# A change to a kernel

A Trainium2 kernel in Tile for eight cores. Each change is traced through the code before it is run; then its result is given, and at the end why.

## The inputs

From the reference program:

~~~python
D_MODEL = 2048
BATCH = 1
SEQ = 256
DEPTH = 1
CHUNK = 64
EPS = 1e-6
M_HEADS = 8
M_QK_DIM = 128
M_V_DIM = D_MODEL // M_HEADS
M_CONV = 4
M_QK = M_HEADS * M_QK_DIM
M_V = M_HEADS * M_V_DIM
A_HEADS = 32
A_KV_HEADS = 4
A_HEAD_DIM = D_MODEL // A_HEADS
A_Q = A_HEADS * A_HEAD_DIM
A_KV = A_KV_HEADS * A_HEAD_DIM
WINDOW = 128
WINDOW_CHUNKS = WINDOW // CHUNK
P_HEADS = 8
P_KEYS = 128
P_EXPERTS = P_KEYS * P_KEYS
P_TOPK = 16
P_QDIM = 256
P_HALF = P_QDIM // 2
P_TOKEN_BLOCK = 128
IN_SPLITS = (M_QK, M_QK, M_V, M_V, M_HEADS, M_HEADS, A_Q, A_KV, A_KV, D_MODEL, D_MODEL)
N_IN = M_QK * 2 + M_V * 2 + M_HEADS * 2 + A_Q + A_KV * 2 + D_MODEL * 2
kernel_name = "hybrid_mlstm_swa_sink_peer_block"
_drawn_inputs = setup_float32
def setup_float32(seed: int = 0) -> dict:
    key = jax.random.key(0)
    ks = jax.random.split(key, 20)
    f32 = jnp.float32
    L = DEPTH
    def nrm(k, shape, scale):
        return jax.random.normal(k, shape, f32) * scale
    return {
        'x': jax.random.normal(ks[0], (BATCH, SEQ, D_MODEL), f32),
        'norm1_w': 1.0 + nrm(ks[1], (L, D_MODEL), 0.02),
        'w_in': nrm(ks[2], (L, D_MODEL, N_IN), D_MODEL ** -0.5),
        'conv_w': nrm(ks[3], (L, M_CONV, 2 * M_QK), M_CONV ** -0.5),
        'b_igate': nrm(ks[4], (L, M_HEADS), 0.1),
        'b_fgate': 3.0 + 3.0 * jax.random.uniform(ks[5], (L, M_HEADS), f32),
        'mlstm_norm_w': 1.0 + nrm(ks[6], (L, M_V_DIM), 0.02),
        'q_norm_w': 1.0 + nrm(ks[7], (L, A_HEAD_DIM), 0.02),
        'k_norm_w': 1.0 + nrm(ks[8], (L, A_HEAD_DIM), 0.02),
        'sinks': nrm(ks[9], (L, A_HEADS), 0.5),
        'w_proj_m': nrm(ks[10], (L, M_V, D_MODEL), M_V ** -0.5),
        'w_proj_a': nrm(ks[11], (L, A_Q, D_MODEL), A_Q ** -0.5),
        'w_out': nrm(ks[12], (L, D_MODEL, D_MODEL), D_MODEL ** -0.5),
        'norm2_w': 1.0 + nrm(ks[13], (L, D_MODEL), 0.02),
        'w_peer_q': nrm(ks[14], (L, D_MODEL, P_HEADS * P_QDIM), D_MODEL ** -0.5),
        'sub_keys': nrm(ks[15], (L, 2, P_KEYS, P_HALF), P_HALF ** -0.5),
        'expert_u': nrm(ks[16], (L, P_EXPERTS, D_MODEL), D_MODEL ** -0.5),
        'expert_v': nrm(ks[17], (L, P_EXPERTS, D_MODEL), P_HEADS ** -0.5),
    }
def setup_float32(seed=0):
    import zlib
    import numpy as np
    out = dict(_drawn_inputs(seed))
    spreads = {}
    factors = {'b_igate': 64.0,
     'mlstm_norm_w': 10.242,
     'q_norm_w': 8.0,
     'k_norm_w': 7.537,
     'sinks': 8.0,
     'norm2_w': 8.895}
    for name, (base, spread) in spreads.items():
        noise = np.random.default_rng([zlib.crc32(name.encode()), seed]).standard_normal(out[name].shape)
        drawn = base * np.exp(spread * noise) if base else spread * noise
        out[name] = __import__('jax').numpy.asarray(drawn.astype(out[name].dtype))
    for name, factor in factors.items():
        out[name] = (out[name] * factor).astype(out[name].dtype)
    return out
def setup_inputs():
    return {k: jnp.asarray(v).astype(jnp.bfloat16) for k, v in setup_float32(0).items()}
~~~

## The kernel

This version passes the check below. Parts that the changes do not touch are left out, as marked.

~~~python
from contextlib import ExitStack
from concourse import mybir
import concourse.bass as bass
ACT = mybir.ActivationFunctionType
ALU = mybir.AluOpType
AX = mybir.AxisListType
BF = mybir.dt.bfloat16
HF = mybir.dt.float16
F32 = mybir.dt.float32
U16 = mybir.dt.uint16
GROUPS = [list(range(8))]
EPS = 1e-6
KB = 1024
# ... lines 14 to 25 left out
def kernel(tc, ins, outs):
    nc = tc.nc
    V, A, PE, PL, SP = nc.vector, nc.scalar, nc.tensor, nc.gpsimd, nc.sync
    out = outs[0]
    es = ExitStack()
    big = es.enter_context(tc.sbuf_pool(name="big", bufs=1))
    cst = es.enter_context(tc.sbuf_pool(name="cst", bufs=1))
    ptr = es.enter_context(tc.psum_pool(name="ptr", bufs=2))
# ... lines 34 to 40 stand in the diff
            n *= d
        n *= 4 if dt == F32 else 2
        n = (n + 31) // 32 * 32
        o = cur[zone]
        cur[zone] = o + n
        return big.tile(shape, dt, name=name, offset=o)
    def mm(name="mm", shape=(128, 512), dt=F32):
        return pmm.tile(list(shape), dt, name=name, tag="mm")
    def trt(shape, name="tr", dt=HF):
        return ptr.tile(list(shape), dt, name=name, tag="tr")
    ET = mybir.EngineType
    SYNC = mybir.DependencyInfo(mybir.DependencyClass.Sync, mybir.DependencyReason.DATA)
    def after(inst, dep):
        tc.add_manual_dep(getattr(inst, "ins", inst), getattr(dep, "ins", dep).name, SYNC, reason="load order")
        return inst
    pid = nc.partition_id()
    es.enter_context(tc.manual_schedule(engines={ET.PE, ET.Activation, ET.DVE, ET.SP, ET.Pool}))
    uT = [at([128, 8, 4, 32, 2], BF, 4 * j, f"uT{j}") for j in range(16)]
    us = {}
    wqk = at([128, 16, 256], BF, 64, "wqk")
    wvm = at([128, 16, 256], BF, 72, "wvm")
    wom = at([128, 16, 256], BF, 80, "wom")
    wqa = at([128, 16, 256], BF, 88, "wqa")
    wkv = at([128, 16, 128], BF, 96, "wkv")
# ... lines 65 to 75 stand in the diff
    onesf = cst.tile([128, 128], F32, name="onesf")
    tri = scr([128, 128], F32, "tri")
    mbig = scr([128, 128], BF, "mbig")
    io2 = cst.tile([128, 128, 2], HF, name="io2")
    io16 = cst.tile([128, 16], HF, name="io16")
    epst = cst.tile([128, 1], F32, name="epst")
    stg = scr([16, 128], BF, "stg")
    stgb = scr([16, 128], BF, "stgb")
    smol = cst.tile([128, 6], BF, name="smol")
    skn = scr([128, 2, 128], BF, "skn")
    zer = scr([128, 128], BF, "zer")
    V.memset(ident[:], 0.0)
    V.memset(zer[:], 0.0)
    V.memset(stgb[:], 0.0)
    V.memset(epst[:], EPS)
    V.memset(onesf[:], 1.0)
    V.memset(mbig[:], 0.0)
    xin = ins["x"][0].rearrange("(b p) d -> p b d", p=128)
    win = ins["w_in"][0].rearrange("(k p) c -> p k c", p=128)
# ... lines 95 to 104 stand in the diff
                        in_=us[j][:, 4 * h:4 * h + 4, :].bitcast(F32).rearrange("p g (b x) -> p g b x", x=32))
    SP.dma_start(out=xt[:, 0, :], in_=xin[:, 0, :])
    SP.dma_start(out=xt[:, 1, :], in_=xin[:, 1, :])
    A.preload_act_table_set("natural_log_exp_and_others")
    A.dma_start(out=stg[:], in_=ins["norm1_w"][0].rearrange("(k p) -> k p", p=128))
    A.dma_start(out=stgb[4:12, :], in_=ins["conv_w"][0].rearrange("j (a c) -> j a c", a=2)[:, :, bass.ds(pid * 128, 128)])
    A.dma_start(out=stgb[12:13, 0:64], in_=ins["q_norm_w"][0:1, :])
    A.dma_start(out=stgb[13:14, 0:64], in_=ins["k_norm_w"][0:1, :])
    PL.affine_select(out=ident[:], in_=ident[:], pattern=[[-1, 128]], compare_op=ALU.not_equal, fill=1.0, base=0, channel_multiplier=1)
    PL.dma_start(out=smol[:, 0:1], in_=ins["b_igate"][0].partition_broadcast(128))
    PL.dma_start(out=smol[:, 1:2], in_=ins["b_fgate"][0].partition_broadcast(128))
    PL.dma_start(out=smol[:, 2:6], in_=ins["sinks"][0].partition_broadcast(128))
# ... lines 117 to 124 stand in the diff
    SP.dma_start(out=wqk[:, :, 0:128], in_=win[:, :, bass.ds(pid * 128, 128)])
    SP.dma_start(out=wqk[:, :, 128:256], in_=win[:, :, bass.ds(pid * 128 + 1024, 128)])
    SP.dma_start(out=wvm[:], in_=win[:, :, bass.ds(pid * 256 + 2048, 256)])
    SP.dma_start(out=wom[:], in_=win[:, :, bass.ds(pid * 256 + 4096, 256)])
    SP.dma_start(out=wg[1][:], in_=win[:, :, bass.ds(pid * 256 + 10768, 256)])
    SP.dma_start(out=wg[0][:], in_=win[:, :, bass.ds(pid * 256 + 8720, 256)])
# ... lines 131 to 137 stand in the diff
    PL.affine_select(out=mbig[:], in_=mbig[:], pattern=[[1, 128]], compare_op=ALU.is_ge, fill=1e30, base=0, channel_multiplier=-1)
    PL.iota(io2[:], pattern=[[1, 128], [0, 2]], base=0, channel_multiplier=0, allow_small_or_imprecise_dtypes=True)
    PL.iota(io16[:], pattern=[[1, 16]], base=0, channel_multiplier=0, allow_small_or_imprecise_dtypes=True)
    dmy = cst.tile([128, 8], F32, name="dmy")
    ss = cst.tile([128, 2, 2], F32, name="ss")
# ... lines 143 to 181 stand in the diff
        for k in range(16):
            PE.matmul(o, lhsT=xnT[:, k, lo:lo + n], rhs=w[:, k, :], start=(k == 0), stop=(k == 15))
    def trn(o, w, c0):
        for k in range(16):
            PE.matmul(o, lhsT=w[:, k, c0:c0 + 128], rhs=xnT[:, k, :], start=(k == 0), stop=(k == 15))
    class Exchange:
        def __init__(self, *dsts):
# ... lines 189 to 225 stand in the diff
    PE.matmul(Fp[:, 1:2], lhsT=tri[:], rhs=lf[:, 1:2], start=False, stop=True)
    Fs = cst.tile([128, 2], F32, name="Fs")
# ... lines 228 to 237 stand in the diff
    vt2 = trt([128, 16], "vt2", BF)
    PE.transpose(vt2[:], stgb[:], ident[0:16, 0:16])
    V.tensor_copy(vec[:, 16:32], vt2[:])
    n2p = trt([128, 2, 2], "n2p", BF)
    for m in range(2):
        PE.transpose(n2p[:, m, 0:1], n2row[:].rearrange("o (q m) -> o m q", m=2)[:, m, :], ident[0:1, 0:1])
    V.tensor_copy(vec[:, 16:18], n2p[:, :, 0])
    kqs = cst.tile([64, 1], F32, name="kqs")
    V.scalar_tensor_tensor(out=kqs[:], in0=vec[0:64, 28:29], scalar=0.125, in1=vec[0:64, 29:30], op0=ALU.mult, op1=ALU.mult)
    mln = cst.tile([128, 2], F32, name="mln")
    V.tensor_scalar(out=mln[:], in0=vec[:, 18:20], scalar1=0.5, scalar2=None, op0=ALU.mult)
    cdg = at([128, 8, 128], BF, 176.5, "cdg")
    for j in range(8):
        V.tensor_scalar(out=cdg[:, j, :], in0=ident[:], scalar1=vec[:, 20 + 2 * (j % 4) + j // 4:21 + 2 * (j % 4) + j // 4], scalar2=None, op0=ALU.mult)
# ... lines 252 to 258 stand in the diff
    mrow = scr([1, 256], F32, "mrow")
    V.tensor_tensor_scan(out=mrow[:], data0=arow[:], data1=arow[:], initial=0.0, op0=ALU.max, op1=ALU.max)
    kn = scr([128, 2, 64], HF, "kn")
    for b in range(2):
        V.tensor_scalar(out=kn[:, b, :], in0=kv[:, b * 128:b * 128 + 64], scalar1=n10[:, 8 + b:9 + b], scalar2=None, op0=ALU.mult)
# ... lines 264 to 273 stand in the diff
    PE.matmul(Mb[:, 128:256], lhsT=onesf[0:1, :], rhs=mrow[:, 128:256], start=True, stop=True)
    PE.matmul(Mb[:, 256:384], lhsT=onesf[0:1, :], rhs=mrow[:, 128:256], start=True, stop=False)
    PE.matmul(Mb[:, 256:384], lhsT=ident[:], rhs=mbig[:], start=False, stop=True)
    for b in range(2):
        PE.matmul(Mb[:, 384 + b:385 + b], lhsT=mrow[:, b * 128:b * 128 + 128], rhs=onesf[0:1, 0:1], start=True, stop=True)
    kt = trt([64, 256], "kt")
    for b in range(2):
        PE.transpose(kt[:, b * 128:b * 128 + 128], kn[:, b, :], idh[:])
    kTa = scr([64, 256], HF, "kTa")
    V.tensor_scalar(out=kTa[:], in0=kt[:], scalar1=kqs[:], scalar2=None, op0=ALU.mult)
    qt = trt([64, 4, 256], "qt")
    for h in range(4):
        for b in range(2):
            PE.transpose(qt[:, h, b * 128:b * 128 + 128], qn[:, b * 4 + h, :], idh[:])
    qTa = scr([64, 4, 256], HF, "qTa")
    V.tensor_copy(qTa[:], qt[:])
    flo = cst.tile([128, 2], F32, name="flo")
    V.scalar_tensor_tensor(out=flo[:], in0=Mb[:, 384:386], scalar=-1.0, in1=Fs[:], op0=ALU.mult, op1=ALU.subtract)
    V.tensor_scalar(out=flo[:], in0=flo[:], scalar1=20.0, scalar2=None, op0=ALU.min)
    A.activation(flo[:], flo[:], ACT.Exp)
# ... lines 294 to 303 stand in the diff
        L = Lp[:].rearrange("p (h s) -> p h s", h=4)
        for h in range(4):
            if b == 0:
                PE.matmul(L[:, h, :], lhsT=qTa[:, h, 0:128], rhs=kTa[:, 0:128], start=True, stop=True)
            else:
                PE.matmul(L[0:64, h, :], lhsT=qTa[:, h, 128:192], rhs=kTa[:, 64:192], start=True, stop=True)
# ... lines 310 to 312 left out
        mx = scr([128, 4], F32, f"mx{b}")
        V.tensor_reduce(out=mx[:], in_=L, axis=AX.X, op=ALU.max)
        V.tensor_tensor(out=mx[:], in0=mx[:], in1=smol[:, 2:6], op=ALU.max)
        se = scr([128, 4], F32, f"se{b}")
        V.tensor_tensor(out=se[:], in0=smol[:, 2:6], in1=mx[:], op=ALU.subtract)
        V.tensor_scalar(out=mx[:], in0=mx[:], scalar1=-1.0, scalar2=None, op0=ALU.mult)
        pe = scr([128, 4, 128], HF, f"pe{b}")
        zz = scr([128, 4], F32, f"zz{b}")
        for h in range(4):
# ... lines 322 to 331 stand in the diff
            PE.matmul(cv[:, a * 256:a * 256 + 256], lhsT=cdg[:, 4 * a + j, :], rhs=cin[:, a, j:j + 256], start=(j == 0), stop=(j == 3))
    th = scr([128, 512], F32, "th")
    A.activation(th[:], cv[:], ACT.Tanh, scale=0.5)
    for b in range(2):
        pe, zz, se = pes[b]
        V.tensor_tensor(out=zz[:], in0=zz[:], in1=se[:], op=ALU.add)
        V.reciprocal(zz[:], zz[:])
        for h in range(4):
            V.tensor_scalar(out=pe[:, h, :], in0=pe[:, h, :], scalar1=zz[:, h:h + 1], scalar2=None, op0=ALU.mult)
    qkT = scr([128, 512], HF, "qkT")
    V.scalar_tensor_tensor(out=qkT[:], in0=th[:], scalar=1.0, in1=cv[:], op0=ALU.add, op1=ALU.mult)
    nat(vp[:, 256:512], wvm, 128)
    hT = [scr([128, 512], HF, "hmT"), scr([128, 512], HF, "haT")]
    pTs = []
    for b in range(2):
        pe = pes[b][0]
        pt = trt([128, 4, 128], "pt")
        for h in range(4):
            PE.transpose(pt[:, h, :], pe[:, h, :], idh[:])
# ... lines 351 to 357 stand in the diff
        pT = pTs[b]
        Op = mm("Op")
        O = Op[:].rearrange("p (h t) -> p h t", h=4)
        if b == 0:
            PE.matmul(Op[:], lhsT=vd[:, 0, :, :], rhs=pT[:], start=True, stop=True)
        else:
            PE.matmul(O[:, :, 0:64], lhsT=vd[:, 1, :, :], rhs=pT[:, :, 0:64], start=True, stop=True)
            PE.matmul(O[:, :, 64:128], lhsT=vd[:, 2, :, :], rhs=pT[:, :, 64:128], start=True, stop=True)
        for e in range(2):
# ... lines 367 to 375 stand in the diff
    PT = scr([128, 384], HF, "PT")
# ... lines 377 to 383 stand in the diff
    nps = []
    for b in range(2):
        np_ = mm("np_")
        nps.append(np_)
        PE.matmul(np_[:, 0:257], lhsT=PT[:, b * 128:b * 128 + 128], rhs=vau[:, 0, :], start=True, stop=(b == 0))
        if b == 1:
            PE.matmul(np_[:, 0:257], lhsT=PT[:, 256:384], rhs=vau[:, 1, :], start=False, stop=True)
        j3 = scr([128, 256], BF, f"j3{b}")
        A.activation(j3[:], np_[:, 0:256], ACT.Square, scale=1.0 / 16, accum_out=st4[:, b, 0:1])
        V.tensor_copy(st4[:, b, 1:2], np_[:, 256:257])
    V.scalar_tensor_tensor(out=st4[:, :, 1:2], in0=st4[:, :, 1:2], scalar=-1.0, in1=st4[:, :, 1:2], op0=ALU.mult, op1=ALU.max)
    V.tensor_tensor(out=st4[:, :, 1:2], in0=st4[:, :, 1:2], in1=flo[:].unsqueeze(2), op=ALU.max)
    V.scalar_tensor_tensor(out=st4[:, :, 2:3], in0=st4[:, :, 1:2], scalar=EPS, in1=st4[:, :, 1:2], op0=ALU.mult, op1=ALU.mult)
    V.scalar_tensor_tensor(out=st4[:, :, 2:3], in0=st4[:, :, 2:3], scalar=1e-18, in1=st4[:, :, 0:1], op0=ALU.max, op1=ALU.add)
    A.preload_act_table_set("natural_log_exp_and_others")
    A.activation(st4[:, :, 3:4], st4[:, :, 2:3], ACT.Ln)
    A.activation(st4[:, :, 3:4], st4[:, :, 3:4], ACT.Exp, scale=-0.5)
    for b in range(2):
        V.scalar_tensor_tensor(out=hn[:, b * 256:b * 256 + 256], in0=nps[b][:, 0:256], scalar=st4[:, b, 3:4], in1=so[:, b * 256:b * 256 + 256], op0=ALU.mult, op1=ALU.mult)
    sg = [None, None]
    def gate(z, mid=None):
        gg = mm("gg")
        trn(gg[:, 0:256], wg[z], 0)
        if mid:
# ... lines 408 to 414 stand in the diff
        ht = trt([128, 2, 256], "ht")
        for j in range(2):
            for b in range(2):
                PE.transpose(ht[:, j, b * 128:b * 128 + 128], hn[:, b * 256 + j * 128:b * 256 + j * 128 + 128], idh[:])
        for j in range(2):
# ... lines 420 to 428 stand in the diff
    st_ = trt([128, 2, 128], "st_", BF)
    for c in range(2):
        PE.transpose(st_[:, c, :], skn[:, c, :], ident[:])
    V.tensor_copy(skT[:], st_[:])
    wo = at([128, 16, 256], BF, 64, "wo")
    wpq = at([128, 16, 256], BF, 72, "wpq")
    def woload(a):
        return SP.dma_start(out=wo[:, :, 64 * a:64 * a + 64], in_=kp(ins["w_out"][0])[:, :, bass.ds(pid * 64 + 512 * a, 64)])
# ... lines 437 to 449 stand in the diff
        for m in range(2):
            zp = mm("zp", (128, 256))
            c = slice(m * 256, m * 256 + 256)
            for k in range(16):
                PE.matmul(zp[:], lhsT=wpj[z][:, k, m * 128:m * 128 + 128],
                          rhs=hall[z][:, k // 2, (k % 2) * 256:(k % 2) * 256 + 256], start=(k == 0), stop=(k == 15))
# ... lines 456 to 465 stand in the diff
        return SP.dma_start(out=vt_[j][:], in_=vin[:, j, :])
    msg = [cst.tile([128, 256], BF, name=f"msg{m}") for m in range(2)]
    sso = cst.tile([128, 2], F32, name="sso")
    x2s = at([128, 512], F32, 168.5, "x2s")
    x2b = at([128, 512], BF, 172.5, "x2b")
    xps = [mm("xp", (128, 256)) for m in range(2)]
    for j in range(2):
        for m in range(2):
            xp = xps[m]
            if j == 0:
                for b in range(2):
                    PE.matmul(xp[:, b * 128:b * 128 + 128], lhsT=xown[:, b, :].rearrange("p (q m) -> p m q", m=2)[:, m, :], rhs=ident[:], start=(b == 0), stop=False)
            for r in range(8):
                PE.matmul(xp[:], lhsT=wo[:, 2 * r + j, :].rearrange("p (q m) -> p m q", m=2)[:, m, :], rhs=yall[j][:, r, :], start=False, stop=(j == 1 and r == 7))
    sp2 = mm("sp2")
    for m in range(2):
# ... lines 482 to 496 stand in the diff
        after(d[0], hist[-n])
        hist.append(d[-1])
    for j in (1, 2):
        metered(uload, j)
    for m in range(2):
        A.copy(x2b[:, m * 256:m * 256 + 256], xps[m][:])
    x2r = cst.tile([128, 2, 256], BF, name="x2r")
    xrt = trt([128, 2, 256], "xrt", BF)
    for m in range(2):
        for b in range(2):
            PE.transpose(xrt[:, b, m * 128:m * 128 + 128], x2b[:, m * 256 + b * 128:m * 256 + b * 128 + 128], ident[:])
    A.copy(x2r[:].rearrange("p b (q m) -> p b m q", m=2), xrt[:].rearrange("p b (m q) -> p b m q", m=2))
    ssx = cst.tile([128, 2], F32, name="ssx")
    V.tensor_reduce(out=ssx[:], in_=ssr[:].rearrange("p r b -> p b r"), axis=AX.X, op=ALU.add)
    rs2 = cst.tile([128, 2], F32, name="rs2")
    A.activation(rs2[:], ssx[:], ACT.Ln, scale=1.0 / 2048, bias=epst[:])
    A.activation(rs2[:], rs2[:], ACT.Exp, scale=-0.5)
    dgs = []
    for b in range(2):
        dg = at([128, 128], F32, 173.5 + 0.5 * b, f"dg{b}")
        V.tensor_scalar(out=dg[:], in0=identf[:], scalar1=rs2[:, b:b + 1], scalar2=None, op0=ALU.mult)
        dgs.append(dg)
    qqs = [mm("qq", (128, 256)) for m in range(2)]
    rp = mm("rp")
    rb = cst.tile([128, 256], BF, name="rb")
    for j in range(2):
        for m in range(2):
            if (j, m) == (0, 1):
                for b in range(2):
                    PE.matmul(rp[:, b * 128:b * 128 + 128], lhsT=onesf[:], rhs=dgs[b][:], start=True, stop=True)
                V.tensor_copy(rb[:], rp[:, 0:256])
            for r in range(8):
                PE.matmul(qqs[m][:], lhsT=wpq[:, 2 * r + j, m * 128:m * 128 + 128], rhs=xall[j][:, r, :], start=(j == 0 and r == 0), stop=(j == 1 and r == 7))
    qf = at([128, 512], F32, 170.5, "qf")
    for m in range(2):
        A.copy(qf[:, m * 256:m * 256 + 256], qqs[m][:])
    xs = at([128, 16, 256], HF, 136, "xs")
    for j in range(2):
        for q in range(2):
            V.tensor_tensor(out=xs[:].rearrange("p (r j) t -> p j r t", j=2)[:, j, 4 * q:4 * q + 4, :], in0=xall[j][:, 4 * q:4 * q + 4, :],
                            in1=rb[:].unsqueeze(1).to_broadcast([128, 4, 256]), op=ALU.mult)
    sc = mm("sc")
    for b in range(2):
        for c in range(2):
# ... lines 541 to 548 stand in the diff
    bst = cst.tile([128, 2, 16], F32, name="bst")
    pos = cst.tile([128, 2, 16], U16, name="pos")
    pab = cst.tile([128, 2, 2, 16], U16, name="pab")
    pabf = cst.tile([128, 2, 2, 16], HF, name="pabf")
    msg2 = [cst.tile([128, 3, 16], HF, name=f"msg2{b}") for b in range(2)]
    def topk(b):
# ... lines 555 to 563 left out
        V.tensor_tensor(out=cd[:], in0=v16[:, b, 0, :].unsqueeze(2).to_broadcast([128, 16, 16]), in1=v16[:, b, 1, :].unsqueeze(1).to_broadcast([128, 16, 16]), op=ALU.add)
# ... lines 565 to 577 left out
        V.scalar_tensor_tensor(out=nm[:], in0=bst[:, b, 0:1], scalar=-1.0, in1=rs2[:, b:b + 1], op0=ALU.mult, op1=ALU.mult)
        ge = cst.tile([128, 16], F32, name=f"ge{b}")
        gz = cst.tile([128, 1], F32, name=f"gz{b}")
        A.activation(ge[:], bst[:, b, :], ACT.Exp, scale=rs2[:, b:b + 1], bias=nm[:], accum_out=gz[:])
        A.preload_act_table_set("gelu_and_others")
        V.tensor_scalar(out=pab[:, b, 0, :], in0=pos[:, b, :], scalar1=4, scalar2=None, op0=ALU.logical_shift_right)
        V.tensor_scalar(out=pab[:, b, 1, :], in0=pos[:, b, :], scalar1=15, scalar2=None, op0=ALU.bitwise_and)
        V.tensor_copy(pabf[:, b, :, :], pab[:, b, :, :])
        eq = at([128, 2, 16, 16], HF, 134 + b, f"eq{b}")
        V.tensor_tensor(out=eq[:], in0=pabf[:, b, :, :].unsqueeze(3).to_broadcast([128, 2, 16, 16]),
                        in1=io16[:].unsqueeze(1).unsqueeze(1).to_broadcast([128, 2, 16, 16]), op=ALU.is_equal)
        V.tensor_tensor(out=eq[:], in0=eq[:], in1=l16[:, b, :, :].unsqueeze(2).to_broadcast([128, 2, 16, 16]), op=ALU.mult)
        with nc.allow_low_precision("integers below 128 are exact in float16"):
# ... lines 591 to 601 stand in the diff
    O1 = [at([128, 64, 16, 2], HF, 128 + 4 * b, f"O1_{b}") for b in range(2)]
    idx = [cst.tile([128, 3, 128], HF, name=f"idx{b}") for b in range(2)]
    pend = {}
    def upair(jp):
        up = mm("up")
# ... lines 607 to 615 left out
    def routea(b):
        irs[b] = cst.tile([128, 3, 8, 16], HF, name=f"ir{b}")
        A.copy(irs[b][:], iall[b][:].rearrange("p r (g k) -> p g r k", k=16))
    def routeb(b):
        ir = irs[b]
        it = trt([128, 3, 128], "it")
        for q in range(3):
            PE.transpose(it[:, q, :], ir[:, q, :, :].rearrange("p r k -> p (r k)"), idh[:])
        A.copy(idx[b][:], it[:])
    def oneh1(b):
        V.tensor_tensor(out=O1[b][:], in0=idx[b][:, 0, :].rearrange("p (a b) -> p a b", b=2).unsqueeze(2).to_broadcast([128, 64, 16, 2]),
                        in1=io1[:].unsqueeze(1).to_broadcast([128, 64, 16, 2]), op=ALU.is_equal)
        V.tensor_tensor(out=O1[b][:], in0=O1[b][:], in1=idx[b][:, 2, :].rearrange("p (a b) -> p a b", b=2).unsqueeze(2).to_broadcast([128, 64, 16, 2]), op=ALU.mult)
    def onehot(g):
        b, t0 = g // 4, (g % 4) * 32
        O2 = at([128, 16, 128, 2], HF, 168.5 + 8 * (g % 3), f"O2_{g}")
        V.tensor_tensor(out=O2[:], in0=idx[b][:, 1, t0:t0 + 32].rearrange("p (a b) -> p a b", b=2).unsqueeze(2).to_broadcast([128, 16, 128, 2]),
                        in1=io2[:].unsqueeze(1).to_broadcast([128, 16, 128, 2]), op=ALU.is_equal)
        pend[g] = O2
    def gmat(g):
        b, t0 = g // 4, (g % 4) * 32
        Gp = mm("Gp")
        for t in range(32):
            PE.matmul(Gp[:, t * 16:t * 16 + 16], lhsT=pend[g][:, t // 2, :, t % 2], rhs=O1[b][:, (t0 + t) // 2, :, t % 2], start=True, stop=True)
        A.copy(Gs[b][:, :, t0:t0 + 32], Gp[:].rearrange("p (t i) -> p i t", i=16))
    def pmul(b, c):
        V.tensor_tensor(out=P[b][:, 4 * c:4 * c + 4, :], in0=Gs[b][:, 4 * c:4 * c + 4, :], in1=GA[:, 4 * c:4 * c + 4, b * 128:b * 128 + 128], op=ALU.mult)
    metered(uload, 3)
    ut(1)
    metered(uload, 4)
    upair(0)
    ut(2)
    metered(vload, 0)
    metered(uload, 5)
# ... lines 650 to 654 left out
    ut(3)
    metered(uload, 6)
# ... lines 657 to 659 left out
    ut(4)
# ... lines 661 to 665 left out
    ut(5)
# ... lines 667 to 674 left out
    metered(uload, 7)
# ... lines 676 to 681 left out
    ut(6)
    for j in range(13, 16):
        metered(vload, j, 2)
    for c in range(3):
        pmul(0, c)
    upair(6)
    gelu(6)
# ... lines 689 to 718 stand in the diff
    for e in range(7):
        vpart(e)
    topk(1)
    ut(7)
    routea(1)
# ... lines 724 to 730 left out
    for g in range(5, 8):
        onehot(g)
        if g < 7:
            vpart(2 * g - 3)
            vpart(2 * g - 2)
# ... lines 736 to 758 stand in the diff
~~~

## The check

Each version is built for the chip and then run in the instruction-level simulator with its race detector on. The run must end, and the outputs must be finite and agree with the reference within bounds. A version can fail by a data race, a semaphore race, a deadlock, NaN or inf, wrong values, a read of memory that it has not written, or a refusal by the build. The simulator fills memory that was never written with NaN and refuses most reads of bytes that still belong to an earlier tile. Tile gives a tile its slot at its first write; tiles of one tag take their slots in the order in which the code first writes them, while other ready work may be reordered; a deadlock over slots is found when the kernel is built.

## Change 1, to the kernel above

~~~diff
--- before.py
+++ after.py
@@ -34,7 +34,7 @@
     pmm = es.enter_context(tc.psum_pool(name="pmm", bufs=6))
     def at(shape, dt, kb, name):
         return big.tile(shape, dt, name=name, offset=int(kb * KB))
-    cur = {"scr": 35 * KB}
+    cur = {"scr": 16 * KB}
     def scr(shape, dt, name, zone="scr"):
         n = 1
         for d in shape[1:]:
@@ -65,11 +65,10 @@
     wif = at([128, 16, 16], BF, 100, "wif")
     wg = [at([128, 16, 256], BF, 100.5, "wgm"), at([128, 16, 256], BF, 108.5, "wga")]
     xt = at([128, 2, 2048], BF, 128, "xt")
-    xnT = at([128, 16, 256], HF, 136, "xnT")
+    xnT = at([128, 16, 256], BF, 136, "xnT")
     hall = [at([128, 8, 512], HF, 144, "hmall"), at([128, 8, 512], HF, 152, "haall")]
     wpj = [at([128, 16, 256], BF, 160, "wpm"), at([128, 16, 256], BF, 168.5, "wpa")]
     xown = cst.tile([128, 2, 256], BF, name="xown")
-    xh = xt[:].bitcast(HF)
     ident = cst.tile([128, 128], BF, name="ident")
     idh = cst.tile([128, 128], HF, name="idh")
     identf = cst.tile([128, 128], F32, name="identf")
@@ -95,10 +94,11 @@
     kp = lambda ap: ap.rearrange("(k p) c -> p k c", p=128)
     uin = ins["expert_u"][0].rearrange("(j p) d -> p j d", p=128)
     vin = ins["expert_v"][0].rearrange("(j p) d -> p j d", p=128)
-    def uload(j):
-        us[j] = at([128, 8, 512], BF, (117, 184.5, 176.5, 117, 184.5, 176.5, 117, 176.5)[j], f"us{j}")
+    def uload(j, aa=range(4)):
+        if j not in us:
+            us[j] = at([128, 8, 512], BF, (117, 184.5, 176.5, 117, 184.5, 176.5, 117, 176.5)[j], f"us{j}")
         src = ins["expert_u"][0][256 * j:256 * j + 256, :].rearrange("(g y) (a d) -> a y g d", y=32, a=4)
-        return [SP.dma_start(out=us[j][32 * a:32 * a + 32, :, :], in_=src[a]) for a in range(4)]
+        return [SP.dma_start(out=us[j][32 * a:32 * a + 32, :, :], in_=src[a]) for a in aa]
     def ut(j):
         for h in range(2):
             V.transpose(out=uT[2 * j + h][:].rearrange("p b g y m -> p g b (y m)").bitcast(F32),
@@ -117,8 +117,8 @@
     n2row = scr([1, 256], BF, "n2row")
     PL.dma_start(out=n2row[:].rearrange("o (a c) -> o a c", a=4), in_=ins["norm2_w"].rearrange("o (a r c) -> o a r c", a=4, r=8)[:, :, bass.ds(pid, 1), :].rearrange("o a r c -> o a (r c)"))
     PL.dma_start(out=stgb[2:4, :], in_=ins["mlstm_norm_w"][0].rearrange("(k p) -> k p", p=128))
+    SP.dma_start(out=wqa[:], in_=win[:, :, bass.ds(pid * 256 + 6160, 256)])
     SP.dma_start(out=wif[:], in_=win[:, :, 6144:6160])
-    SP.dma_start(out=wqa[:], in_=win[:, :, bass.ds(pid * 256 + 6160, 256)])
     kvh = pid // 2
     SP.dma_start(out=wkv[:, :, 0:64], in_=win[:, :, bass.ds(kvh * 64 + 8208, 64)])
     SP.dma_start(out=wkv[:, :, 64:128], in_=win[:, :, bass.ds(kvh * 64 + 8464, 64)])
@@ -131,7 +131,6 @@
     SP.dma_start(out=skn[:], in_=ins["sub_keys"][0].rearrange("c k h -> k c h"))
     for b in range(2):
         SP.dma_start(out=xown[:, b, :].rearrange("p (a c) -> p a c", a=4), in_=xin[:, b, :].rearrange("p (a r c) -> p a r c", a=4, r=8)[:, :, bass.ds(pid, 1), :].rearrange("p a r c -> p a (r c)"))
-    uload(0)
     SP.dma_start(out=wpj[1][:], in_=kp(ins["w_proj_a"][0]))
     SP.dma_start(out=wpj[0][:], in_=kp(ins["w_proj_m"][0]))
     PL.affine_select(out=tri[:], in_=onesf[:], pattern=[[1, 128]], compare_op=ALU.is_ge, fill=0.0, base=0, channel_multiplier=-1)
@@ -143,39 +142,46 @@
     sst = cst.tile([128, 2], F32, name="sst")
     lg = cst.tile([128, 2], F32, name="lg")
     rs1 = cst.tile([128, 2], F32, name="rs1")
-    jnk = at([128, 1024], BF, 178.5, "jnk")
-    jnk2 = at([128, 1024], BF, 60, "jnk2")
     V.tensor_copy(idh[:], ident[:])
-    jnk3 = at([128, 1024], BF, 62, "jnk3")
-    for b in range(2):
-        A.activation(jnk[:], xt[:, b, 0:1024], ACT.Square, accum_out=ss[:, b, 0:1])
-        V.scalar_tensor_tensor(out=(jnk2, jnk3)[b][:], in0=xt[:, b, 1024:2048], scalar=1.0, in1=xt[:, b, 1024:2048], op0=ALU.mult, op1=ALU.mult, accum_out=ss[:, b, 1:2])
-        V.tensor_tensor(out=sst[:, b:b + 1], in0=ss[:, b, 0:1], in1=ss[:, b, 1:2], op=ALU.add)
-        A.activation(lg[:, b:b + 1], sst[:, b:b + 1], ACT.Ln, scale=1.0 / 2048, bias=epst[:])
-        A.activation(rs1[:, b:b + 1], lg[:, b:b + 1], ACT.Exp, scale=-0.5)
-    for b in range(2):
-        V.tensor_scalar(out=xh[:, b, :], in0=xt[:, b, :], scalar1=rs1[:, b:b + 1], scalar2=None, op0=ALU.mult)
+    jnk = [[at([128, 1024], BF, 178.5 + 2 * b, f"jnk{b}") for b in range(2)], [at([128, 1024], BF, 182.5 + 2 * b, f"jnl{b}") for b in range(2)]]
+    def sumsq(b):
+        A.activation(jnk[0][b][:], xt[:, b, 0:1024], ACT.Square, accum_out=ss[:, b, 0:1])
+        V.scalar_tensor_tensor(out=jnk[1][b][:], in0=xt[:, b, 1024:2048], scalar=1.0, in1=xt[:, b, 1024:2048], op0=ALU.mult, op1=ALU.mult, accum_out=ss[:, b, 1:2])
     wu = mm("wu")
-    NW = 44
-    for i in range(NW):
-        PE.matmul(wu[:, 0:128], lhsT=ident[:], rhs=(ident if i == 0 else zer)[:], start=(i == 0), stop=(i == NW - 1))
-    vt = trt([128, 16], "vt", BF)
-    PE.transpose(vt[:], stg[:], ident[0:16, 0:16])
+    NW = (28, 14)
+    def warm(i0, i1):
+        for i in range(i0, i1):
+            PE.matmul(wu[:, 0:128], lhsT=ident[:], rhs=(ident if i == 0 else zer)[:], start=(i == 0), stop=(i == sum(NW) - 1))
+    warm(0, NW[0])
     vec = cst.tile([128, 32], F32, name="vec")
-    V.tensor_copy(vec[:, 0:16], vt[:])
-    for q in range(8):
-        t = trt([128, 2, 256], "xtr")
-        for kk in range(2):
-            k = 2 * q + kk
-            for b in range(2):
-                PE.transpose(t[:, kk, b * 128:b * 128 + 128], xh[:, b, k * 128:k * 128 + 128], idh[:])
-        for kk in range(2):
-            k = 2 * q + kk
-            if q not in (1, 3, 6):
-                V.tensor_scalar(out=xnT[:, k, :], in0=t[:, kk, :], scalar1=vec[:, k:k + 1], scalar2=None, op0=ALU.mult)
+    xts = [mm("xtr", (128, 4, 256), BF) for q in range(4)]
+    sumsq(0)
+    for b in range(2):
+        for q in range(4):
+            for kk in range(4):
+                PE.transpose(xts[q][:, kk, b * 128:b * 128 + 128], xt[:, b, (4 * q + kk) * 128:(4 * q + kk) * 128 + 128], ident[:])
+        if b == 0:
+            vt = trt([128, 16], "vt", BF)
+            PE.transpose(vt[:], stg[:], ident[0:16, 0:16])
+            V.tensor_copy(vec[:, 0:16], vt[:])
+    for q in range(4):
+        for kk in range(4):
+            k = 4 * q + kk
+            if q in (0, 2):
+                V.tensor_scalar(out=xnT[:, k, :], in0=xts[q][:, kk, :], scalar1=vec[:, k:k + 1], scalar2=None, op0=ALU.mult)
             else:
-                A.mul(xnT[:, k, :], t[:, kk, :], vec[:, k:k + 1])
+                A.mul(xnT[:, k, :], xts[q][:, kk, :], vec[:, k:k + 1])
+    warm(NW[0], sum(NW))
+    sumsq(1)
     V.tensor_copy(identf[:], wu[:, 0:128])
+    V.tensor_tensor(out=sst[:], in0=ss[:, :, 0], in1=ss[:, :, 1], op=ALU.add)
+    A.activation(lg[:], sst[:], ACT.Ln, scale=1.0 / 2048, bias=epst[:])
+    A.activation(rs1[:], lg[:], ACT.Exp, scale=-0.5)
+    epsb = cst.tile([128, 2], F32, name="epsb")
+    hrs = cst.tile([128, 2], F32, name="hrs")
+    rs3 = cst.tile([128, 1], F32, name="rs3")
+    rbf = scr([128, 256], F32, "rbf")
+    dgx = scr([128, 2, 128], F32, "dgx")
     io1 = cst.tile([128, 16, 2], HF, name="io1")
     V.tensor_copy(io1[:], io2[:, bass.ds(pid * 16, 16), :])
     def nat(o, w, lo=0, n=128):
@@ -189,37 +195,66 @@
             self.dsts = dsts
             self.cm = tc.collective(replica_groups=GROUPS, shared_outs=list(dsts), sems=len(dsts))
             self.cc = self.cm.__enter__()
-            self.mark = PL.memset(dmy[:], 0.0)
             self.n = 0
-        def send(self, src, pat="R p f -> S p R f", a2a=False):
+            self.w = 0
+            self.inc = []
+        def trig(self, src, pat="R p f -> S p R f", a2a=False):
             i = self.n
             self.n += 1
-            r = self.cc.sems[i]
             kw = {"rearrange": pat} if a2a else {"repeat": pat}
-            inc = self.cc.remote_dma_broadcast_einops(self.dsts[i], src, remote_sem=r, **kw)
-            self.cc.wait_inc(r, inc, acquire=[self.dsts[i]])
-            if self.n == len(self.dsts):
+            self.inc.append(self.cc.remote_dma_broadcast_einops(self.dsts[i], src, remote_sem=self.cc.sems[i], **kw))
+            return PL.memset(dmy[:], 0.0)
+        def wait(self):
+            i = self.w
+            self.w += 1
+            self.cc.wait_inc(self.cc.sems[i], self.inc[i], acquire=[self.dsts[i]])
+            if self.w == len(self.dsts):
                 self.cm.__exit__(None, None, None)
+        def send(self, *a, **k):
+            m = self.trig(*a, **k)
+            self.wait()
+            return m
+    yall = [at([128, 8, 256], HF, 128 + 4 * m, f"yall{m}") for m in range(2)]
+    xall = [at([128, 8, 256], BF, 56 + 4 * m, f"xall{m}") for m in range(2)]
+    ssr = cst.tile([128, 8, 2], F32, name="ssr")
+    iall = [cst.tile([128, 8, 48], HF, name=f"iall{b}") for b in range(2)]
+    ex = Exchange(hall[1][:], hall[0][:], yall[0][:], yall[1][:], xall[0][:], xall[1][:], ssr[:], iall[0][:], iall[1][:])
+    qp = mm("qp")
+    for b in range(2):
+        nat(qp[:, b * 256:b * 256 + 256], wqa, b * 128)
+    sq = scr([128, 512], F32, "sq")
+    A.activation(sq[:], qp[:], ACT.Square)
+    n10 = cst.tile([128, 10], F32, name="n10")
+    V.tensor_reduce(out=n10[:, 0:8], in_=sq[:].rearrange("p (a d) -> p a d", d=64), axis=AX.X, op=ALU.add)
     gp = mm("gp")
     for b in range(2):
         nat(gp[:, b * 16:b * 16 + 16], wif, b * 128)
     gt = cst.tile([128, 2, 2], F32, name="gt")
+    V.tensor_scalar(out=epsb[:], in0=sst[:], scalar1=EPS / 2048, scalar2=EPS * EPS, op0=ALU.mult, op1=ALU.add)
+    V.tensor_scalar(out=hrs[:], in0=rs1[:], scalar1=0.5, scalar2=None, op0=ALU.mult)
+    gr = cst.tile([128, 2, 2], F32, name="gr")
     for j in range(2):
-        V.tensor_scalar(out=gt[:, j, :], in0=gp[:, 0:32].rearrange("p (b c) -> p b c", b=2)[:, :, bass.ds(pid + 8 * j, 1)].rearrange("p b c -> p (b c)"),
-                        scalar1=smol[:, j:j + 1], scalar2=None, op0=ALU.add)
+        V.tensor_tensor(out=gr[:, j, :], in0=gp[:, 0:32].rearrange("p (b c) -> p b c", b=2)[:, :, bass.ds(pid + 8 * j, 1)].rearrange("p b c -> p (b c)"),
+                        in1=rs1[:], op=ALU.mult)
+        V.tensor_scalar(out=gt[:, j, :], in0=gr[:, j, :], scalar1=smol[:, j:j + 1], scalar2=None, op0=ALU.add)
     fab = cst.tile([128, 2], F32, name="fab")
     V.scalar_tensor_tensor(out=fab[:], in0=gt[:, 1, :], scalar=-1.0, in1=gt[:, 1, :], op0=ALU.mult, op1=ALU.max)
     A.activation(fab[:], fab[:], ACT.Exp, scale=-1.0)
     A.activation(fab[:], fab[:], ACT.Ln, bias=1.0)
     lf = cst.tile([128, 2], F32, name="lf")
     V.scalar_tensor_tensor(out=lf[:], in0=gt[:, 1, :], scalar=0.0, in1=fab[:], op0=ALU.min, op1=ALU.subtract)
-    qp = mm("qp")
-    for b in range(2):
-        nat(qp[:, b * 256:b * 256 + 256], wqa, b * 128)
-    sq = scr([128, 512], F32, "sq")
-    A.activation(sq[:], qp[:], ACT.Square)
-    n10 = cst.tile([128, 10], F32, name="n10")
-    V.tensor_reduce(out=n10[:, 0:8], in_=sq[:].rearrange("p (a d) -> p a d", d=64), axis=AX.X, op=ALU.add)
+    kv = mm("kv")
+    for b in range(2):
+        nat(kv[:, b * 128:b * 128 + 128], wkv, b * 128)
+    nat(kv[:, 256:320], wkv[:, :, 64:128], 64)
+    rp1 = mm("rp1")
+    PE.matmul(rp1[0:64, 256:257], lhsT=identf[:, 64:128], rhs=rs1[:, 0:1], start=True, stop=True)
+    PE.matmul(rp1[64:128, 256:257], lhsT=identf[:, 0:64], rhs=rs1[:, 1:2], start=True, stop=True)
+    for b in range(2):
+        V.tensor_scalar(out=dgx[:, b, :], in0=identf[:], scalar1=rs1[:, b:b + 1], scalar2=None, op0=ALU.mult)
+        PE.matmul(rp1[:, b * 128:b * 128 + 128], lhsT=onesf[:], rhs=dgx[:, b, :], start=True, stop=True)
+    V.tensor_copy(rs3[:], rp1[:, 256:257])
+    V.tensor_copy(rbf[:], rp1[:, 0:256])
     Fp = mm("Fp")
     PE.matmul(Fp[:, 0:1], lhsT=tri[:], rhs=lf[:, 0:1], start=True, stop=True)
     PE.matmul(Fp[:, 1:2], lhsT=onesf[:], rhs=lf[:, 0:1], start=True, stop=False)
@@ -228,10 +263,6 @@
     V.tensor_copy(Fs[:], Fp[:, 0:2])
     av = cst.tile([128, 2], F32, name="av")
     V.tensor_tensor(out=av[:], in0=gt[:, 0, :], in1=Fs[:], op=ALU.subtract)
-    kv = mm("kv")
-    for b in range(2):
-        nat(kv[:, b * 128:b * 128 + 128], wkv, b * 128)
-    nat(kv[:, 256:320], wkv[:, :, 64:128], 64)
     ar = mm("ar")
     for b in range(2):
         PE.transpose(ar[0:1, b * 128:b * 128 + 128], av[:, b:b + 1], identf[:])
@@ -252,7 +283,10 @@
     j4 = scr([128, 64], BF, "j4")
     for b in range(2):
         A.activation(j4[:], kv[:, b * 128:b * 128 + 64], ACT.Square, accum_out=n10[:, 8 + b:9 + b])
-    A.activation(n10[:], n10[:], ACT.Ln, scale=1.0 / 64, bias=epst[:])
+    V.scalar_tensor_tensor(out=n10[:, 0:8].rearrange("p (b h) -> p b h", b=2), in0=n10[:, 0:8].rearrange("p (b h) -> p b h", b=2), scalar=1.0 / 64,
+                           in1=epsb[:].unsqueeze(2).to_broadcast([128, 2, 4]), op0=ALU.mult, op1=ALU.add)
+    V.scalar_tensor_tensor(out=n10[:, 8:10], in0=n10[:, 8:10], scalar=1.0 / 64, in1=epsb[:], op0=ALU.mult, op1=ALU.add)
+    A.activation(n10[:], n10[:], ACT.Ln)
     A.activation(n10[:], n10[:], ACT.Exp, scale=-0.5)
     arow = scr([1, 256], F32, "arow")
     V.tensor_copy(arow[:], ar[0:1, 0:256])
@@ -264,10 +298,11 @@
     qn = scr([128, 8, 64], HF, "qn")
     V.tensor_tensor(out=qn[:], in0=qp[:].rearrange("p (a d) -> p a d", d=64), in1=n10[:, 0:8].unsqueeze(2).to_broadcast([128, 8, 64]), op=ALU.mult)
     vd = scr([128, 3, 2, 64], HF, "vd")
-    for j, c0 in ((0, 64), (1, 256), (2, 192)):
-        A.copy(vd[:, j, :, :], kv[:, c0:c0 + 64].unsqueeze(1).to_broadcast([128, 2, 64]))
+    for j, c0, rr in ((0, 64, rs1[:, 0:1]), (1, 256, rs3[:]), (2, 192, rs1[:, 1:2])):
+        A.mul(vd[:, j, :, :], kv[:, c0:c0 + 64].unsqueeze(1).to_broadcast([128, 2, 64]), rr)
     qk = mm("qk")
     trn(qk[:, 0:256], wqk, 0)
+    trn(qk[:, 256:512], wqk, 128)
     Mb = mm("Mb")
     PE.matmul(Mb[:, 0:128], lhsT=onesf[0:1, :], rhs=mrow[:, 0:128], start=True, stop=False)
     PE.matmul(Mb[:, 0:128], lhsT=ident[:], rhs=mbig[:], start=False, stop=True)
@@ -294,10 +329,13 @@
     DT = scr([128, 384], F32, "DT")
     A.activation(DT[:, 0:256], Mb[:, 0:256], ACT.Exp, scale=-1.0, bias=av[:, 0:1])
     A.activation(DT[:, 256:384], Mb[:, 256:384], ACT.Exp, scale=-1.0, bias=av[:, 1:2])
-    trn(qk[:, 256:512], wqk, 128)
     cin = scr([128, 2, 259], HF, "cin")
     V.memset(cin[:, :, 0:3], 0.0)
-    V.tensor_copy(cin[:, :, 3:259], qk[:].rearrange("p (a t) -> p a t", a=2))
+    V.tensor_tensor(out=cin[:, :, 3:259], in0=qk[:].rearrange("p (a t) -> p a t", a=2), in1=rbf[:].unsqueeze(1).to_broadcast([128, 2, 256]), op=ALU.mult)
+    vau = scr([128, 2, 257], HF, "vau")
+    V.memset(vau[:, :, 256:257], 1.0)
+    vp = mm("vp")
+    nat(vp[:, 0:256], wvm, 0)
     pes = []
     for b in range(2):
         Lp = mm("Lp")
@@ -322,10 +360,6 @@
             A.activation(pe[:, h, :], L[:, h, :], ACT.Exp, bias=mx[:, h:h + 1], accum_out=zz[:, h:h + 1])
         A.activation(se[:], se[:], ACT.Exp)
         pes.append((pe, zz, se))
-    vau = scr([128, 2, 257], HF, "vau")
-    V.memset(vau[:, :, 256:257], 1.0)
-    vp = mm("vp")
-    nat(vp[:, 0:256], wvm, 0)
     cv = mm("cv")
     for a in range(2):
         for j in range(4):
@@ -351,7 +385,8 @@
         pT = scr([128, 4, 128], HF, f"pT{b}")
         V.tensor_copy(pT[:], pt[:])
         pTs.append(pT)
-    A.copy(vau[:, :, 0:256], vp[:].rearrange("p (b c) -> p b c", b=2))
+    for b in range(2):
+        A.mul(vau[:, b, 0:256], vp[:, b * 256:b * 256 + 256], rs1[:, b:b + 1])
     op_ = mm("op")
     nat(op_[:, 0:256], wom, 0)
     for b in range(2):
@@ -367,9 +402,7 @@
             eng = V.tensor_copy if e else A.copy
             eng(hT[1][e * 64:e * 64 + 64, :].rearrange("p (j t) -> p j t", j=2)[:, :, b * 128:b * 128 + 128],
                 Op[e * 64:e * 64 + 64, :].rearrange("p (j e t) -> p j e t", j=2, e=2)[:, :, e, :])
-    x_ha = Exchange(hall[1][:])
-    x_ha.send(hT[1][:])
-    x_hm = Exchange(hall[0][:])
+    ex.send(hT[1][:])
     Sp = mm("Sp")
     PE.matmul(Sp[:, 0:256], lhsT=qkT[:, 256:384], rhs=qkT[:, 0:256], start=True, stop=True)
     PE.matmul(Sp[:, 256:384], lhsT=qkT[:, 384:512], rhs=qkT[:, 128:256], start=True, stop=True)
@@ -377,7 +410,8 @@
     V.scalar_tensor_tensor(out=PT[:], in0=Sp[:, 0:384], scalar=0.25 * 128 ** -0.5, in1=DT[:], op0=ALU.mult, op1=ALU.mult)
     nat(op_[:, 256:512], wom, 128)
     so = scr([128, 512], F32, "so")
-    A.activation(so[:], op_[:], ACT.Tanh, scale=0.5)
+    for b in range(2):
+        A.activation(so[:, b * 256:b * 256 + 256], op_[:, b * 256:b * 256 + 256], ACT.Tanh, scale=hrs[:, b:b + 1])
     V.tensor_scalar(out=so[:], in0=so[:], scalar1=1.0, scalar2=None, op0=ALU.add)
     hn = scr([128, 512], HF, "hn")
     st4 = cst.tile([128, 2, 4], F32, name="st4")
@@ -408,7 +442,8 @@
             mid()
         trn(gg[:, 256:512], wg[z], 128)
         s = at([128, 512], F32, 176.5 + 2 * z, f"sg{z}")
-        A.activation(s[:], gg[:], ACT.Tanh, scale=0.5)
+        V.tensor_tensor(out=s[:].rearrange("p (m t) -> p m t", m=2), in0=gg[:].rearrange("p (m t) -> p m t", m=2), in1=rbf[:].unsqueeze(1).to_broadcast([128, 2, 256]), op=ALU.mult)
+        A.activation(s[:], s[:], ACT.Tanh, scale=0.5)
         V.tensor_scalar(out=s[:], in0=s[:], scalar1=1.0, scalar2=0.5, op0=ALU.add, op1=ALU.mult)
         sg[z] = s
     def mid():
@@ -420,9 +455,7 @@
             V.tensor_scalar(out=hT[0][:, j * 256:j * 256 + 256], in0=ht[:, j, :], scalar1=mln[:, j:j + 1], scalar2=None, op0=ALU.mult)
     gate(1)
     mid()
-    x_hm.send(hT[0][:])
-    yall = [at([128, 8, 256], HF, 128 + 4 * m, f"yall{m}") for m in range(2)]
-    x_y = Exchange(yall[0][:], yall[1][:])
+    hm_mark = ex.send(hT[0][:])
     gate(0)
     A.preload_act_table_set("natural_log_exp_and_others")
     skT = cst.tile([128, 2, 128], F32, name="skT")
@@ -437,13 +470,13 @@
     def wpqload(a):
         src = ins["w_peer_q"][0].rearrange("(a r x m) c -> a x r (m c)", a=4, r=8, m=2)
         return SP.dma_start(out=wpq[32 * a:32 * a + 32, :, :].rearrange("x (r m) c -> x r (m c)", m=2), in_=src[a])
-    after(woload(0), x_hm.mark)
+    woload(0)
     woload(1)
-    after(woload(2), x_y.mark)
+    after(woload(2), hm_mark)
     woload(3)
     for a in range(4):
         wpqload(a)
-    ut(0)
+    uload(0, range(2))
     yT = [cst.tile([128, 256], HF, name=f"yT{m}") for m in range(2)]
     yb = [at([128, 512], F32, 180.5, "yb0"), at([128, 512], F32, 182.5, "yb1")]
     for z in (1, 0):
@@ -456,10 +489,8 @@
             V.tensor_tensor(out=yb[z][:, c], in0=zp[:], in1=sg[z][:, c], op=ALU.mult)
             if z == 0:
                 V.tensor_tensor(out=yT[m][:], in0=yb[0][:, c], in1=yb[1][:, c], op=ALU.add)
-                x_y.send(yT[m][:])
-    xall = [at([128, 8, 256], BF, 160 + 4 * m, f"xall{m}") for m in range(2)]
-    ssr = cst.tile([128, 8, 2], F32, name="ssr")
-    x_x = Exchange(xall[0][:], xall[1][:], ssr[:])
+                y_mark = ex.send(yT[m][:])
+    after(uload(0, range(2, 4))[0], y_mark)
     vt_ = [None] * 16
     def vload(j):
         vt_[j] = at([128, 2048], BF, 64 + 4 * j, f"v{j}")
@@ -482,15 +513,14 @@
         c = slice(m * 256, m * 256 + 256)
         V.tensor_scalar(out=msg[m][:], in0=xps[m][:], scalar1=vec[:, 16 + m:17 + m], scalar2=None, op0=ALU.mult)
         A.activation(x2s[:, c], xps[m][:], ACT.Square)
-        x_x.send(msg[m][:])
+        ex.send(msg[m][:])
     for b in range(2):
         for m in range(2):
             PE.matmul(sp2[:, b:b + 1], lhsT=x2s[:, m * 256 + b * 128:m * 256 + b * 128 + 128], rhs=onesf[:, 0:1], start=(m == 0), stop=(m == 1))
-    V.tensor_copy(sso[:], sp2[:, 0:2])
-    x_x.send(sso[:])
-    iall = [cst.tile([128, 8, 48], HF, name=f"iall{b}") for b in range(2)]
-    x_i = [Exchange(iall[0][:])]
-    hist = [x_i[0].mark] * 3
+    A.copy(sso[:], sp2[:, 0:2])
+    x_mark = ex.send(sso[:])
+    ut(0)
+    hist = [x_mark] * 3
     def metered(f, j, n=2):
         d = f(j)
         d = d if isinstance(d, list) else [d]
@@ -541,8 +571,7 @@
             PE.matmul(sc[:, b * 256 + c * 128:b * 256 + c * 128 + 128], lhsT=qf[:, c * 256 + b * 128:c * 256 + b * 128 + 128], rhs=skT[:, c, :], start=True, stop=True)
     sc1 = at([128, 256], F32, 125, "sc1")
     A.copy(sc1[:], sc[:, 256:512])
-    rcv = {(0, 0): cst.tile([128, 8, 64], BF, name="rcv00")}
-    x_r = []
+    rcv = {}
     v16 = cst.tile([128, 2, 2, 16], F32, name="v16")
     i16 = cst.tile([128, 2, 2, 16], U16, name="i16")
     l16 = cst.tile([128, 2, 2, 16], HF, name="l16")
@@ -591,11 +620,7 @@
             V.tensor_reduce(out=msg2[b][:, 0:2, :], in_=eq[:], axis=AX.X, op=ALU.add)
         V.reciprocal(gz[:], gz[:])
         V.tensor_scalar(out=msg2[b][:, 2, :], in0=ge[:], scalar1=gz[:], scalar2=None, op0=ALU.mult)
-        x_i[b].send(msg2[b][:].rearrange("p q k -> p (q k)"))
-        if b == 0:
-            x_i.append(Exchange(iall[1][:]))
-        else:
-            x_r.append(Exchange(rcv[0, 0][:]))
+        ex.send(msg2[b][:].rearrange("p q k -> p (q k)"))
     GA = at([128, 16, 256], HF, 144, "GA")
     P = [at([128, 16, 128], HF, 152 + 4 * b, f"P{b}") for b in range(2)]
     Gs = [at([128, 16, 128], HF, 160 + 4 * b, f"Gs{b}") for b in range(2)]
@@ -689,30 +714,27 @@
     fin = at([128, 2, 256], BF, 189.5, "fin")
     fall = at([128, 8, 256], BF, 136, "fall")
     oap = out[0].rearrange("(b p) (a r c) -> b a p r c", p=128, a=4, r=8)
-    def vchunk(b, i, more=None):
+    def vchunk(b, i):
         op2 = mm("op2")
         for n, e in enumerate(range(16)):
             PE.matmul(op2[:], lhsT=P[b][:, e, :], rhs=vt_[e][:, i * 512:i * 512 + 512], start=(n == 0), stop=(n == 15))
-        vout(b, i, op2, more)
-    def vout(b, i, op2, more=None):
+        vout(b, i, op2)
+    def vout(b, i, op2):
         ev = at([128, 8, 64], BF, 184.5 + (b * 4 + i) % 4, f"ev{b}{i}")
         A.copy(ev[:], op2[:].rearrange("p (s c) -> p s c", s=8))
-        if (b, i) != (0, 0):
-            rcv[b, i] = at([128, 8, 64], BF, 160 + 4 * b + i, f"rcv{b}{i}")
-            x_r.append(Exchange(rcv[b, i][:], *([more[:]] if more else [])))
-        x_r[-1].send(ev[:], "R p S f -> S p R f", True)
+        fx.trig(ev[:], "R p S f -> S p R f", True)
     ops = []
     def vpart(e):
         for i in range(4):
             PE.matmul(ops[i][:], lhsT=P[0][:, e, :], rhs=vt_[e][:, i * 512:i * 512 + 512], start=(e == 0), stop=(e == 15))
     def vsum(b, i):
+        fx.wait()
         rc = rcv[b, i][:]
         fs = at([128, 64], F32, 188.5 + 0.25 * ((b * 4 + i) % 2), f"fs{b}{i}")
         V.tensor_reduce(out=fs[:], in_=rc.rearrange("p r c -> p c r"), axis=AX.X, op=ALU.add)
         V.tensor_tensor(out=fin[:, b, i * 64:i * 64 + 64], in0=fs[:], in1=x2r[:, b, i * 64:i * 64 + 64], op=ALU.add)
-    def emit(b, c0, c1):
-        f = at([128, 8, c1 - c0], BF, 140 + 4 * (c0 > 0), f"f{b}{c0}") if b else fall
-        Exchange(f[:]).send(fin[:, b, c0:c1])
+    def emit(b, c0, c1, f):
+        fx.send(fin[:, b, c0:c1])
         for a in range(c0 // 64, c1 // 64):
             SP.dma_start(out=oap[b, a], in_=f[:, :, a * 64 - c0:a * 64 - c0 + 64])
     ops += [mm("op2") for i in range(4)]
@@ -736,23 +758,25 @@
         gmat(g)
     for c in range(4):
         pmul(1, c)
+    rcv.update({(b, i): at([128, 8, 64], BF, 160 + 4 * b + i, f"rcv{b}{i}") for b in range(2) for i in range(4)})
+    f10 = at([128, 8, 192], BF, 140, "f10")
+    f13 = at([128, 8, 64], BF, 144, "f13")
+    fx = Exchange(*[rcv[0, i][:] for i in range(4)], fall[:], *[rcv[1, i][:] for i in range(3)], f10[:], rcv[1, 3][:], f13[:])
     for e in range(11, 16):
         vpart(e)
     for i in range(4):
         vout(0, i, ops[i])
-    vchunk(1, 0)
     for i in range(4):
         vsum(0, i)
-    emit(0, 0, 256)
+    emit(0, 0, 256, fall)
+    vchunk(1, 0)
+    vsum(1, 0)
     vchunk(1, 1)
-    vsum(1, 0)
+    vsum(1, 1)
     vchunk(1, 2)
-    vsum(1, 1)
     vsum(1, 2)
-    emit(1, 0, 192)
-    f3 = at([128, 8, 64], BF, 144, "f3")
-    vchunk(1, 3, f3)
+    emit(1, 0, 192, f10)
+    vchunk(1, 3)
     vsum(1, 3)
-    x_r[-1].send(fin[:, 1, 192:256])
-    SP.dma_start(out=oap[1, 3], in_=f3[:])
+    emit(1, 192, 256, f13)
     es.close()
~~~

### Trace

1. Hunks in order.
 - The scratch cursor starts at 16 KiB, not 35. `xnT` becomes BF and `xh` goes.
 - `uload` gains `aa`, and `wqa` loads before `wif`. `uload(0)` is split into halves around the y send.
 - The norm block now transposes raw `xt` into four BF `mm` tiles `xts`. The factor `rs1` is applied later through `rs1`, `rs3`, `rbf`, `epsb` and `hrs`.
 - `Exchange` is split into `trig` and `wait`. One `ex` holds nine destinations; a later `fx` holds eleven.
 - `yall`, `xall`, `ssr` and `iall` are created early, with `xall` moved to 56 KiB.
 - `kv`, the second `qk` half and `vp` move earlier.
 - `vd`, `vau`, `so`, `cin`, the gates and `sg` take the new scale. `sso` is copied by ScalarE, and `ut(0)` moves later.
 - The tail is reordered around `fx`.

2. Does scratch reach `xall` at 56 KiB?
 - Up to `n2row`: tri 512, mbig, stg and stgb 256 each, skn 512, zer 256, n2row 512, giving 2560.
 - `rbf` and `dgx` add 2048; sq 2048, mrow and arow 2048, j4 128, kn 256, qn 1024, vd 768, kTa 512 and qTa 2048 bring it to 13440.
 - DT 1536, cin 1056, vau 1056, the small tiles 192, pe 2048, th 2048, qkT 1024, hT 2048, pT 2048, PT 768, so 2048, hn 1024 and j3 1024 make 31360.
 - 16384 + 31360 = 47744, against 57344. There is more than 9 KiB of room in the printed allocations.
 - `ut(2)` writes 16–24 KiB; scratch there (tri, skn, rbf, sq and so on) has its last readers earlier in the program, `skn` at `st_` and `rbf` in `gate(0)`. `ut(0)` and `ut(1)` write 0–16 KiB, now untouched by scratch.

3. Which bytes does `ex` claim early, and are they in use?
 - `yall` is 128–136 KiB, exactly `xt`. The readers of `xt` are the 32 transposes and the two `sumsq` calls, all written before `ex = Exchange(...)`, so the claim follows them.
 - `hall` at 144–160 has no earlier user. `xnT` at 136–144 is outside every claim.
 - `xall` at 56–64 shares bytes with `uT14` and `uT15`, written only by `ut(7)` after `topk(1)`. `xall` is last read for `xs`, before that.
 - The old 160–168 place would have collided with `wpj[0]`, still being read; the move avoids it.

4. Do semaphore indices match destinations?
 - `ex` sends hT[1], hT[0], yT[0], yT[1], msg[0], msg[1], sso, then one per `topk`. That is nine, in the order of the destination list; `w == 9` exits, in `topk(1)`, printed before `fx`. The call `topk(0)` lies in omitted lines, so its position cannot be read.
 - `fx`: four `vout` triggers take 0–3, four `vsum` waits take 0–3, and `emit` takes 4, which is `fall`.
 - `vchunk(1,0)` and `vsum(1,0)` take 5, then 6 and 7; `emit(1,0,192,f10)` takes 8, rcv[1,3] takes 9 and f13 takes 10. At each wait `self.w` names the destination that the next read uses. Within each collective every transfer has its own semaphore, so there no increment can fill another's wait.

5. Do the `fx` buffers land on live bytes?
 - rcv occupies 160–168, where `Gs` stood; `pmul(1,c)` is its last reader and precedes `fx`. `fall` and `f10` lie on `xs` at 136–144, and `f13` on `GA`, whose last printed reads are also earlier.
 - `ev1i` reuses `ev0i`'s KiB. All four waits on block 0 precede `vchunk(1,0)` in the code. How the builder tracks the source read of a remote send is not printed, and the Trainium skill does not say.

6. Could the marks form a cycle on SP?
 - `woload(2)` waits for the memset after the hm trigger. That trigger needs weights whose loads stand earlier on SP.
 - The second half of `us[0]` waits for the y mark, which needs `hall`, filled by the two `hT` sends, and `wpj`, loaded before. `ut(0)` on VectorE comes after the sso send, so VectorE does not block the y path on it. `us[1]` waits for `x_mark`, which does not need `us[0]`. No cycle.
 - `ut(0)` needs all four `a` parts: `range(2)` and `range(2, 4)` write the same tile, since `if j not in us` keeps it.

7. PSUM slots: six `mm` slots.
 - wu is 1, xts 2–5, qp 6, gp 7; wu is released by `V.tensor_copy(identf[:], wu[:, 0:128])` and the four xts by the `xnT` scaling, which qp already needs, so a slot is free for gp.
 - Then kv 8, rp1 9, Fp 10, ar 11, qk 12, Mb 13, vp 14, Lp 15 and 16, cv 17, op 18. qk may need qp gone: `qn` reads it, needing only n10. Live around cv are vp, both Lp, cv and parts of Mb and qk, at most six; Op 20 may need vp, whose last read `A.mul(vau...)` precedes it on ScalarE. No circular wait.
 - `xts` is 4·256·2 = 2048 bytes, one bank. Each transpose writes 128 contiguous BF elements, an even run on aligned words, which the Trainium skill's "PSUM — Partial Sum Buffer" states land at their own addresses.
 - The `wu` accumulation stays open across the transposes, but those go to other banks, so its bits survive. In `rp1` every matmul is a single start/stop group; a later start clears bits, not data, so columns 0–256 all keep their values.

8. Is the deferred norm algebraically right?
 - Query: q = rs1·raw, so raw·rsqrt(S/64 + eps/rs1²) is needed, and 1/rs1² = sst/2048 + eps. `epsb` is sst·EPS/2048 + EPS². It agrees, and the `(b h)` view gives four heads per block as `qp` is laid out.
 - `rs3`: lhsT `identf[:, 64:128]` with `rs1[:, 0:1]` gives tokens 64–127 on partitions 0–63; the second matmul gives tokens 128–191 on 64–127. `kv[:, 256:320]` was computed with `lo=64`, the same tokens.
 - `rbf[p,t]`: ones times diag(rs1) gives rs1 of token t on every partition, right for the transposed `qk` and `gg`. `hrs` is 0.5·rs1 for `so`; `vau` is scaled per block; `gr` by rs1 on both gate columns. Every consumer of `xnT` (qp, gp, kv, qk, vp, op, gg) is covered.

9. Operands and first writes.
 - `gr`, `cin` and `s` each have one PSUM input. `rs1` is written by ScalarE before every consumer; `identf` precedes `dgx`; `vec[:, 0:16]` precedes the `xnT` scaling, with `vt` transposed between the two b passes.
 - `A.mul` takes `[128,1]` scale operands. jnk tiles run 178.5–186.5, where `us` and `sg` come later. `A.copy(sso...)` reads PSUM, legal for ScalarE.

10. Precision: `xnT` in BF carries about 2^-9 relative rounding in place of fp16. The inputs and weights are BF already and errors average over 2048 terms. The factors on gates and head norms could amplify it, but nothing printed shows the bound crossed.

11. Weighing: no certain fault was found. The riskiest new access is the early remote claim of `yall` over `xt`, closed by all `xt` reads standing before `ex = Exchange(hall[1][:], ...)`. What remains is the BF rounding and builder behaviour with nine or eleven semaphores in one collective. The forecast is a pass.

Verdict before the run: it passes the check (chance of passing: 77 in 100).

### Result

The version passed the check.

## Why change 1 passed

A near version deadlocked:

~~~text
concourse.bass_interp.DeadlockException: Deadlock detected!
Tile qkT_680 (needed by I-681, InstTensorScalarPtr from kernel.py::376) is waiting for a slot of tag 'offset=57216 bytes=1024 bufs=1 align_bytes=32' of pool 'big' (bufs=1); live tiles on the bytes of that tag's free slots: xall0_329.
If tiles on the same bytes must be live at the same time, give one of them other bytes, for example with offset= or a larger ring window.
Core 0, ins I-706, InstTensorCopy from kernel.py::386 deadlocked waiting for instruction I-681, InstTensorScalarPtr from kernel.py::376 to start in instruction I-706
[cut]
~~~

From that version to this one:

~~~diff
--- before.py
+++ after.py
@@ -35,5 +35,5 @@
     def at(shape, dt, kb, name):
         return big.tile(shape, dt, name=name, offset=int(kb * KB))
-    cur = {"scr": 35 * KB}
+    cur = {"scr": 16 * KB}
     def scr(shape, dt, name, zone="scr"):
         n = 1
~~~

The easiest place to break is where the scratch run meets `xall`. `ex = Exchange(...)` is opened before `qp`, so `xall0` (`56 + 4 * m`, bytes 57344 to 61440) is live long before x is sent. The printed `scr` tiles add up to 21376 bytes up to and including `th`, and to 31360 in all. With `cur = {"scr": 16 * KB}` they end at 47744, which is 9600 bytes below `xall0`.

With `35 * KB`, `th` ends at 35840 + 21376 = 57216, exactly the offset in the message. `qkT` then covers 57216 to 58240, of which 896 bytes lie in `xall0`. It waits for those bytes to be released. That release comes only after `xall` has been sent and read, and the send needs the mLSTM output, which needs `qkT`. The message names this pair: `qkT_680` waiting, `xall0_329` live.

The deciding rule, that a tile waits for every live tile on its bytes, comes from the message. That listing the destination in `shared_outs` makes it live early is read from the code and the message together. Deferring `rs1` is sound too: `epsb`, `hrs`, `rs3`, `rbf` and the per-block scales cover each printed use of `xnT`.

On a chip. No chip run of this version is shown, and a pass in the simulator leaves that open.

The trace in hindsight. The forecast was right. Step 2 decided it: its sum of 31360 and end at 47744 recount correctly, and it put the question of scratch reaching `xall` directly. Step 11 ranks the claim of `yall` over `xt` as the riskiest access, while the near run shows that the scratch end against `xall0` was the tight place. The pass settles, for the simulator only, the doubts on BF rounding in step 10, on the `ev` source in step 5, and on nine and eleven semaphores in step 11. Step 4 left the position of `topk(0)` to omitted lines; step 2 could count printed allocations only.

To carry over. To be applied buffer by buffer: when a collective's destination buffers are claimed earlier at fixed offsets, add up in bytes the whole run of tiles placed below them and check that no tile first written after the claim reaches a buffer's offsets while it is needed to produce what must still be sent into that buffer.
